# A change to a kernel

A Trainium2 kernel in raw Bass. Each change is traced through the code before it is run; then its result is given, and at the end why.

## The inputs

From the reference program:

~~~python
D_MODEL = 1024
BATCH = 1
SEQ = 256
DEPTH = 1
DEC_BATCH = 8
DEC_SEQ = 16
PAST_LEN = 512
CHUNK = 64
Q_BLOCK = 128
TOK_BLOCK = 128
EPS = 1e-6
H_A = 8
KVH_A = 2
GRP_A = H_A // KVH_A
DH_A = 64
H_IDX = 8
D_IDX = 64
TOPK_MAX = 256
H_B = 4
DK_B = 64
DV_B = 128
ROT_BASE = 10000.0
W_A = H_A * DH_A
W_B = H_B * DV_B
D_MIX = W_A + W_B
SPLIT_SIZES = (H_A * DH_A, KVH_A * DH_A, KVH_A * DH_A, H_IDX * D_IDX, D_IDX, H_IDX,
               H_B * DK_B, H_B * DK_B, H_B * DV_B, W_B)
D_IN = H_A * DH_A + 2 * KVH_A * DH_A + H_IDX * D_IDX + D_IDX + H_IDX + 2 * H_B * DK_B + H_B * DV_B + W_B
N_KEYS = 128
N_EXPERTS = N_KEYS * N_KEYS
PEER_HEADS = 8
PEER_TOPK = 16
D_PKEY = 256
D_PHALF = D_PKEY // 2
kernel_name = 'hybrid_dsa_retention_peer_stream_step'
_drawn_inputs = setup_inputs
def setup_inputs(seed: int = 0) -> dict:
    key = jax.random.key(seed)
    ks = jax.random.split(key, 16)
    def nrm(k, shape, s):
        return jax.random.normal(k, shape, jnp.float32) * s
    return {
        'x_prompt': nrm(ks[0], (BATCH, SEQ, D_MODEL), 1.0),
        'x_sample': nrm(ks[1], (DEC_BATCH, DEC_SEQ, D_MODEL), 1.0),
        'cache_attn_k': nrm(ks[2], (DEPTH, DEC_BATCH, PAST_LEN, KVH_A, DH_A), 1.0),
        'cache_attn_v': nrm(ks[3], (DEPTH, DEC_BATCH, PAST_LEN, KVH_A, DH_A), 1.0),
        'cache_idx_k': nrm(ks[4], (DEPTH, DEC_BATCH, PAST_LEN, D_IDX), 1.0),
        'state_retention': nrm(ks[5], (DEPTH, DEC_BATCH, H_B, DK_B, DV_B), 0.5),
        'ln1_g': 1.0 + nrm(ks[6], (DEPTH, D_MODEL), 0.02),
        'w_in': nrm(ks[7], (DEPTH, D_MODEL, D_IN), D_MODEL ** -0.5),
        'w_out': nrm(ks[8], (DEPTH, D_MIX, D_MODEL), D_MIX ** -0.5),
        'ln2_g': 1.0 + nrm(ks[9], (DEPTH, D_MODEL), 0.02),
        'peer_w_query': nrm(ks[10], (DEPTH, D_MODEL, PEER_HEADS * D_PKEY), D_MODEL ** -0.5),
        'peer_keys1': nrm(ks[11], (DEPTH, N_KEYS, D_PHALF), D_PHALF ** -0.5),
        'peer_keys2': nrm(ks[12], (DEPTH, N_KEYS, D_PHALF), D_PHALF ** -0.5),
        'peer_u': nrm(ks[13], (DEPTH, N_EXPERTS, D_MODEL), D_MODEL ** -0.5),
        'peer_v': nrm(ks[14], (DEPTH, N_EXPERTS, D_MODEL), PEER_HEADS ** -0.5),
        'ln_final_g': 1.0 + nrm(ks[15], (D_MODEL,), 0.02),
    }
def setup_inputs(seed=0):
    import zlib
    import numpy as np
    out = dict(_drawn_inputs(seed))
    spreads = {}
    factors = {}
    for name, (base, spread) in spreads.items():
        noise = np.random.default_rng([zlib.crc32(name.encode()), seed]).standard_normal(out[name].shape)
        drawn = base * np.exp(spread * noise) if base else spread * noise
        out[name] = jnp.asarray(drawn.astype(out[name].dtype))
    for name, factor in factors.items():
        out[name] = (out[name] * factor).astype(out[name].dtype)
    return out
~~~

## The kernel

This version passes the check below. Parts that the changes do not touch are left out, as marked.

~~~python
from contextlib import ExitStack
import numpy as np
import concourse.bass as bass
from concourse import mybir
F32 = mybir.dt.float32
BF16 = mybir.dt.bfloat16
U32 = mybir.dt.uint32
ALU = mybir.AluOpType
ACT = mybir.ActivationFunctionType
AX = mybir.AxisListType
P = 128
D = 1024
# ... lines 13 to 65 left out
def build(nc, a, o):
    with ExitStack() as ctx:
        def sb(name, shape, dt=F32):
            return ctx.enter_context(nc.sbuf_tensor(name, shape, dt))
        def sem(name):
            return ctx.enter_context(nc.semaphore(name))
        x = sb("x", [P, TILES, D])
        ident = sb("ident", [P, P])
        ident_bf = sb("ident_bf", [P, P], BF16)
        pair = sb("pair", [P, P])
        last_ids = sb("last_ids", [P, 5], U32)
        keysT = sb("keysT", [P, 2, NK])
        ids = sb("ids", [P, RING * KP], U32)
        gates = sb("gates", [P, RING * KP])
        kd = sb("kd", [P, 2 * HB + STREAMS * HB])
        m16 = sb("m16", [P, STEPS])
        half4 = sb("half4", [P, HB])
        zdot = sb("zdot", [P, G])
        zact = sb("zact", [P, G])
        wgt = sb("wgt", [P, G])
        sumsq, ms, rstd = sb("sumsq", [P, 9]), sb("ms", [P, 9]), sb("rstd", [P, 9])
        bn6, mv = sb("bn6", [P, HB, 6]), sb("mv", [P, HB, 2])
        veps, rstd4 = sb("veps", [P, HB]), sb("rstd4", [P, HB])
        rowmax, negmax = sb("rowmax", [P, 8]), sb("negmax", [P, 8])
        esum, resum = sb("esum", [P, 8]), sb("resum", [P, 8])
        top8 = sb("top8", [P, 8])
        below, gsum, rgsum, euler = sb("below", [P, KP]), sb("gsum", [P, 1]), sb("rgsum", [P, 1]), sb("euler", [P, 1])
        rows = sb("rows", [P, G, 2 * D])
        wt = sb("wt", [P, 6, KC * 512])
        masks = sb("masks", [P, 2 * D])
        work = sb("work", [P, 4128])
        keep = sb("keep", [P, 2048])
        root, half_sum = sb("root", [P, 1]), sb("half_sum", [P, 1])
        ps = ctx.enter_context(nc.psum_tensor("ps", [P, 8, 512], F32))
        psf = ps[:, :, :].rearrange("p b n -> p (b n)")
        rowf = rows[:, :, :].rearrange("p g n -> p (g n)")
        wtf = wt[:, :, :].rearrange("p s n -> p (s n)")
# ... lines 103 to 109 stand in the diff
            if k < 0:
                return n % G, n // G + 1, n - G
            s = k % WIDE
            return s, (SWITCH // G if s < G else 0) + k // WIDE + 1, n - G if k < G else n - WIDE
        dmask_a = at(masks, 0, HB * 2 * P).rearrange("p (h i) -> p h i", h=HB)
        cs_a = at(masks, 1536, TILES * 2 * 2 * DK // 2).rearrange("p (t i q d) -> p t i q d", t=TILES, i=2, q=2)
        B = wtf[:, SLOT:3 * SLOT]
        C = wtf[:, 3 * SLOT:4 * SLOT]
        hT12 = at(B, 0, KC * 2 * P).rearrange("p (c t) -> p c t", c=KC)
        kT0 = at(B, 2048, 256).rearrange("p (s t) -> p s t", s=2)
        e8 = at(B, 2304, P)
        bar = at(B, 2432, 2 * P)
        hT0 = at(B, 2688, KC * P).rearrange("p (c t) -> p c t", c=KC)
        hnat = at(work, 0, 2 * D).rearrange("p (b n) -> p b n", b=2)
        g1b = at(work, 2048, D)
        w_kv = at(B, 3712, KC * NKV).rearrange("p (c n) -> p c n", c=KC)
        qiT0 = at(B, 3712, HI * P).rearrange("p (g h t) -> p g h t", h=HI, t=STEPS)
        WZ = 8 * 144
        relu0 = at(B, 6848, HI * P)
        score0 = at(B, 6144, P)
        bias0 = at(B, 6272, 64).bitcast(BF16)
        qaT0 = at(B, 6336, GRP * P).rearrange("p (g t) -> p g t", g=GRP)
        prob0 = at(B, 3712, 8 * P).rearrange("p (j t) -> p j t", j=8)
        probT0 = at(B, 6848, 8 * P)
        mixT0 = at(B, 4736, KC * P).rearrange("p (c t) -> p c t", c=KC)
        rot0 = at(work, 0, 512).rearrange("p (h e d) -> p h e d", h=2 * HB, e=2)
        prod0 = at(work, 512, 512)
        qT0 = at(work, 1536, 256).rearrange("p (s t) -> p s t", s=2)
        am0 = at(work, 1792, 512).rearrange("p (h i) -> p h i", h=HB)
        gs0 = at(work, 2304, 512)
        mixnat0 = at(work, 2816, 512)
        kvnat = (at(x[:, 1, :], 0, NKV), at(x[:, 1, :], NKV, NKV), at(x[:, 2, :], 0, NKV))
        kaT01 = at(x[:, 1, :], 2 * NKV, 2 * P)
        kaT2 = at(x[:, 2, :], NKV, P)
        kiw = at(x[:, 2, :], NKV + P, 2 * P)
        kiT2 = x[64:128, 2, NKV + P + 256:NKV + P + 384]
# ... lines 146 to 249 left out
        half_ms, rooted, rsd_dve = sem("half_ms"), sem("rooted"), sem("rsd_dve")
        q_held, q_moved = sem("q_held"), sem("q_moved")
        ret_out, part_sb = sem("ret_out"), sem("part_sb")
        v_landed = [sem(f"v_landed{i}") for i in range(3)]
        last_set = sem("last_set")
        y_half, half_sqd = sem("y_half"), sem("half_sqd")
        ones_set, gf_ps, gf_set = sem("ones_set"), sem("gf_ps"), sem("gf_set")
        ht_ps, ht_act, ht_dve = sem("ht_ps"), sem("ht_act"), sem("ht_dve")
        kv_ps, kv_sb, qi_ps, qi_sb, qa_ps, qa_sb = (sem(n) for n in ("kv_ps", "kv_sb", "qi_ps", "qi_sb", "qa_ps", "qa_sb"))
        vb_ps, vb_sb, qk_ps, rotated, gb_ps, gb_sb = (sem(n) for n in ("vb_ps", "vb_sb", "qk_ps", "rotated", "gb_ps", "gb_sb"))
        kt_ps, kt_sb, w_ps, wz_zero, wz_set = (sem(n) for n in ("kt_ps", "kt_sb", "w_ps", "wz_zero", "wz_set"))
        dots, relued, summed, scored, biased = (sem(n) for n in ("dots", "relued", "summed", "scored", "biased"))
        sc_ps, smax, expd, pscaled, pt_ps, pt_sb, pv_ps, pv_sb = (sem(n) for n in (
            "sc_ps", "smax", "expd", "pscaled", "pt_ps", "pt_sb", "pv_ps", "pv_sb"))
        rt_ps, rt_sb, s_ps, s_masked, kdec = (sem(n) for n in ("rt_ps", "rt_sb", "s_ps", "s_masked", "kdec"))
        o_ps, o_norm, o_var, o_rstd, sp_ps, sp_sb, ss_ps, ss_sb = (sem(n) for n in (
            "o_ps", "o_norm", "o_var", "o_rstd", "sp_ps", "sp_sb", "ss_ps", "ss_sb"))
        q_twice, qz_zero, qz_set, qz_used, kz_set = (sem(n) for n in ("q_twice", "qz_zero", "qz_set", "qz_used", "kz_set"))
        qzb_zero, qzb_set, sel_set = sem("qzb_zero"), sem("qzb_set"), sem("sel_set")
        mt_ps, mt_sb, wout = sem("mt_ps"), sem("mt_sb"), sem("wout")
        h2t_ps, h2t_act, h2t_dve = sem("h2t_ps"), sem("h2t_act"), sem("h2t_dve")
        q_ps, q_sb, sc2_ps, topped, best_set, gexp, chosen, spread_ps, picked = (sem(n) for n in (
            "q_ps", "q_sb", "sc2_ps", "topped", "best_set", "gexp", "chosen", "spread_ps", "picked"))
        dotted, gelued, weighed, diagd, acc, y_init, y_read, y_out = (sem(n) for n in (
            "dotted", "gelued", "weighed", "diagd", "acc", "y_init", "y_read", "y_out"))
        landed = [sem(f"landed{s}") for s in range(WIDE)]
        chain = sem("dve_chain")
        DOTS, CACHE, OWN = (0, 2), 6, 14
        ATT = (0, 1, 3)
        PT = (0, 1, 5)
        H2_STAT, Y_STAT = (3, 4, 6), (5, 7, 8)
        ATT2 = 154
        Y_BANK = (6, 6, 0)
        Q_LOADS = (0, 1, 2, 3, 2, 1, 0, 3)
        HELD, MOVED = len(Q_LOADS), len(Q_LOADS) + 1
        def q_load(u):
            t, h = divmod(u, HP)
# ... lines 287 to 293 stand in the diff
            return {2: 10, 3: 24, 4: 34, 16: 232, 17: 248}.get(u, 16 * u - 34)
        def top16_at(u):
            return scores_at(u) + 3
        def gate_after(u):
            return top16_at(u) + (9 if u in FAST else 13) + (2 if u >= 16 else 0) if u > 1 else 11
        def spread_at(u):
            return {1: 6, 2: 22, 15: 228, 16: 244}.get(u, 16 * u - 10)
        q_psum, sc_psum = ps[:, 4, 0:256], ps[:, 5, 0:256]
        def spread_psum(u):
            return ps[:, 5 if u else 4, 256:256 + 2 * KP]
        def own(u):
            return slice(u % RING * KP, (u % RING + 1) * KP)
        class Clock:
            now = -1
            def until(self, n):
                while self.now < n:
                    yield
            def tick(self, n, *gens):
                self.now = n
                for gen in gens:
                    next(gen, None)
        block = ctx.enter_context(nc.Block())
        @block.sync
        def _(sp):
            sp.dma_start(x[:, 0, :], a["x"][0]).then_inc(x_in[0], 16)
            sp.dma_start(g1b, a["ln1_g"].partition_broadcast(P)).then_inc(g1_in, 16)
            sp.dma_start(ident[:], a["ident"]).then_inc(ident_in, 16)
            sp.dma_start(w_kv.rearrange("p c n -> p (c n)"), a["w_kv"]).then_inc(w_in["kv"], 16)
            sp.dma_start(x[:, 1, :], a["x"][1]).then_inc(x_in[1], 16)
            sp.dma_start(at(rowf, 0, SLOT), a["w_qi"]).then_inc(w_in["qi"], 16)
            sp.dma_start(x[:, 2, :], a["x"][2]).then_inc(x_in[2], 16)
            for name, dst in (("e8", e8), ("bar", bar), ("pair", pair[:]), ("m16", m16[:]),
                              ("iota", at(work, 4096, 32)), ("kd", kd[:]), ("cs", at(masks, 1536, 384)), ("dmask", at(masks, 0, 1024))):
                sp.dma_start(dst, a[name]).then_inc(small_in, 16)
            sp.dma_start(wt[:, 0, :], a["w_qa"]).then_inc(w_in["qa"], 16)
            for i, name in ((4, "qkb"), (3, "vb"), (5, "gb")):
                sp.dma_start(wt[:, i, :], a["w_" + name]).then_inc(w_in[name], 16)
# ... lines 331 to 334 left out
            def load_q(k):
                if k == 1:
                    sp.wait_ge(qa_ps, 3)
                elif 0 < k < 7:
                    sp.wait_ge(q_ps, [u for u in range(UNITS) if q_load(u) < k][-1] + 1)
# ... lines 340 to 397 left out
            sp.dma_start(gfb[0:1, :], a["ln_final_g"].partition_broadcast(1)).then_inc(gf_in, 16)
            sp.wait_ge(y_out, 2)
            sp.wait_ge(v_landed[2], 16)
            for t in range(2):
                sp.dma_start(o["y"][t], x[:, t, :]).then_inc(y_done, 16)
            sp.wait_ge(y_out, 3)
            sp.dma_start(o["y"][2][:, 512:D], x[:, 2, 512:D]).then_inc(y_done, 16)
            sp.wait_ge(sp_out, 16)
            sp.wait_ge(ss_out, 16)
            sp.wait_ge(y_done, 16 * 4)
        @block.gpsimd
        def _(pool):
            def take_rstd(n):
                pool.wait_ge(msd, n + 1)
                pool.tensor_tensor(rstd[:, n:n + 1], ms[:, n:n + 1], half4[:, 0:1], ALU.pow).then_inc(rsd, 1)
            def group_rstd(t):
                pool.wait_ge(o_var, t + 1)
                pool.tensor_tensor(rstd4[:], veps[:], half4[:], ALU.pow).then_inc(o_rstd, 1)
            pool.memset(euler[:], float(np.e))
            pool.memset(half4[:], -0.5).then_inc(half_set, 1)
            pool.wait_ge(half_set, 1)
            for n in range(TILES):
                take_rstd(n)
            pool.wait_ge(kv_ps, TILES)
            pool.memset(wz, 0.0).then_inc(wz_zero, 1)
            group_rstd(0)
            pool.wait_ge(wout, 2)
            pool.memset(wz, 0.0).then_inc(wz_zero, 1)
            take_rstd(H2_STAT[0])
            def gate_exp(u):
                pool.wait_ge(best_set, u + 1)
                pool.tensor_tensor(ebest[:, u % 2, :], euler[:, 0:1].broadcast_to([P, KP]), below[:], ALU.pow).then_inc(gexp, 1)
            gate_exp(0)
            gates_after = {gate_after(u): u for u in range(1, UNITS)}
            def gather(n):
                s, _, before = ring(n)
# ... lines 434 to 442 stand in the diff
                    pool.wait_ge(acc, before // 2 + 1)
                pool.indirect_dma_start(row[s], None, a["uv"], bass.IndirectOffsetOnAxis(
                    ap=ids[:, own(n // KP).start + n % KP:own(n // KP).start + n % KP + 1], axis=0)).then_inc(landed[s], 16)
            def gather_last():
                first = UNITS * KP - 4
                pool.wait_ge(last_set, 1)
                half = [bass.IndirectOffsetOnAxis(ap=last_ids[:, j:j + 1], axis=0) for j in range(4)]
                quarter = bass.IndirectOffsetOnAxis(ap=last_ids[:, 4:5], axis=0)
                halves = a["uv"].rearrange("n (i d) -> (n i) d", i=2)
                quarters = a["uv"].rearrange("n (i d) -> (n i) d", i=4)
                for j in range(4):
                    s, _, before = ring(first + j)
                    pool.wait_ge(acc, before // 2 + 1)
                    pool.indirect_dma_start(row[s][:, 0:D], None, halves, half[j]).then_inc(landed[s], 16)
                for j in range(3):
                    s = ring(first + j)[0]
                    pool.indirect_dma_start(row[s][:, D:2 * D], None, halves, half[j], element_offset=D).then_inc(v_landed[j // 2], 16)
                for e in range(2):
                    s = ring(first + 3)[0]
                    pool.indirect_dma_start(row[s][:, D + e * 512:D + (e + 1) * 512], None, quarters, quarter,
                                            element_offset=D + e * 512).then_inc(v_landed[1 + e], 16)
            for n in range(UNITS * KP):
                if n < UNITS * KP - 4:
                    gather(n)
                elif n == UNITS * KP - 4:
                    gather_last()
                if n in gates_after:
                    gate_exp(gates_after[n])
                if n == 49:
                    group_rstd(1)
                if n == 50:
                    pool.wait_ge(o_ps, 2)
                    pool.memset(wz, 0.0).then_inc(wz_zero, 1)
                if n == 83:
                    take_rstd(H2_STAT[1])
                if n == 103:
# ... lines 479 to 498 left out
        def _(pe):
# ... lines 500 to 525 left out
            def index_queries(t, bank, i0, i1):
                for i in range(i0, i1):
                    j, c = divmod(i, KC)
                    last = mm(ps[:, bank, j * P:(j + 1) * P], w_qi[:, c, j * P:(j + 1) * P], hT(t, c), c == 0, c == KC - 1)
                if i1 == 4 * KC:
                    last.then_inc(qi_ps, 1)
# ... lines 532 to 540 left out
            index_queries(0, 4, 0, 16)
            norm_t(1)
            index_queries(0, 4, 16, 24)
            norm_t(2)
            index_queries(0, 4, 24, 32)
# ... lines 546 to 685 left out
            def query_part(u, part):
# ... lines 687 to 709 left out
                if part == 7:
                    last.then_inc(q_ps, 1)
# ... lines 712 to 714 left out
            def query_scores(u):
                if u == 0:
                    pe.wait_ge(keys_in, 32)
                if u >= 1:
                    pe.wait_ge(topped, u)
                if u >= 2:
                    pe.wait_ge(picked, u + 1 if u - 1 in AHEAD else u)
                pe.wait_ge(q_sb, u + 1)
                for e in range(2):
                    last = mm(sc_psum[:, e * P:(e + 1) * P], qT[:, u % 2, e, :], keysT[:, e, :])
                last.then_inc(sc2_ps, 1)
# ... lines 726 to 751 left out
                    last = mm(ps[:, Y_BANK[t] + e, :], ident[:], x[:, t, e * 512:(e + 1) * 512], t > 0, False)
                last.then_inc(y_init, 1)
            def add_experts(n, stop=False):
                pe.wait_ge(diagd, n + 2)
                for e in range(2):
                    if n == UNITS * KP - 4 and e == 0:
                        pe.wait_ge(v_landed[0], 32)
                    if n == UNITS * KP - 2:
                        if e == 1:
                            last.then_inc(y_half, 1)
                        pe.wait_ge(v_landed[1 + e], 16 if e else 32)
                    for j in range(2):
                        s = ring(n + j)[0]
                        last = mm(ps[64 * j:64 * j + 64, Y_BANK[n // (HP * KP)] + e, :], diag[s], row[s][:, D + e * 512:D + (e + 1) * 512], n == 0, stop)
                last.then_inc(acc, 1)
                if UNITS * KP - 12 <= n < UNITS * KP - 4:
                    for i in range(13 if n == UNITS * KP - 6 else 5):
                        mm(ps[:, 6, :], ident_bf[:], ident_bf[:].rearrange("p (g t) -> p g t", g=1).broadcast_to([P, 4, P]))
            mm(ps[:, 2, 0:P], e8[64:64 + HI, :], kiw[64:64 + HI, P:2 * P]).then_inc(w_ps, 1)
            h2_t0(0)
            index_queries(1, 6, 0, 3)
            h2_t0(1)
            index_queries(1, 6, 3, 7)
            query(0)
            index_queries(1, 6, 7, 9)
            query_scores(0)
            index_queries(1, 6, 9, 32)
            pe.wait_ge(gb_sb, 1)
            index_queries(2, 7, 0, 4)
            pe.wait_ge(qi_sb, 2)
            pe.wait_ge(wz_set, 2)
            dots_1(0)
            dots_1(1)
            dots_1(2)
            sums_1(0)
            spread_first()
            dots_1(3)
# ... lines 789 to 798 stand in the diff
            add_experts(2)
            pe.wait_ge(scored, 2)
            later_qa(2)
            later_qa(3)
            add_experts(4)
            clock = Clock()
            until = clock.until
            def next_queries():
                for u in range(2, UNITS):
                    yield from until(q_at(u))
                    for part in range(8):
                        query_part(u, part)
                        if part == 7 or part == 3 and u > 3 or part % 2 and u not in HURRIED:
                            yield
            def next_scores():
                for u in range(2, UNITS):
                    yield from until(scores_at(u))
                    query_scores(u)
            def next_spreads():
                for u in range(1, UNITS):
                    yield from until(spread_at(u))
                    spread_out(u)
            PROJECTIONS = ((16, "qkb", 1, 3), (26, "vb", 1, 3), (32, "vb", 2, 2),
                           (36, "gb", 1, 3), (42, "qkb", 2, 2), (48, "gb", 2, 3))
            def projections():
                for start, name, t, bank in PROJECTIONS:
                    yield from until(start)
                    w, s = {"qkb": (w_qkb, qk_ps), "vb": (w_vb, vb_ps), "gb": (w_gb, gb_ps)}[name]
                    if start == 16:
                        pe.wait_ge(expd, 3)
                    if start == 26:
                        pe.wait_ge(rotated, 2)
                    if start == 32:
                        pe.wait_ge(pv_sb, 3)
                    if start == 36:
                        pe.wait_ge(vb_sb, 2)
                    if start == 42:
# ... lines 836 to 940 left out
            def states_2():
                pe.wait_ge(kz_set, 4)
# ... lines 943 to 971 left out
                mm(ps[:, 3 * (b % 2), :], qiT2[r, b, :, :], cki[r, b // 2, :]).then_inc(dots, 1)
            def sums_2(b):
                if b == 0:
                    pe.wait_ge(wz_set, 3)
                pe.wait_ge(relued, CACHE + b + 1)
                mm(ps[:, 2, :], wz[:, b * P:(b + 1) * P], relu2[:, b % 2, :], b == 0, b == 7).then_inc(summed, 1)
            def scores_2(b):
                if b == 0:
                    pe.wait_ge(biased, 3)
                    pe.wait_ge(mt_sb, 3)
                    pe.wait_ge(ss_sb, HB)
                    pe.wait_ge(qzb_set, 2)
                    pe.wait_ge(sel_set, 1)
                else:
                    pe.wait_ge(expd, ATT[2] + b)
                pe.wait_ge(ckv_in[b % 4], 32 * (b // 4 + 1))
                lhs = qzb[:, b, :, :, :]
                mm(ps[:, 0, :], lhs, ckv[b % 4][:, 0:PAST], True, False)
                mm(ps[:, 0, :], selb[:, b, :, :], bias2[:, 0:512], False, True)
                mm(ps[:, 1, 0:P], lhs, kaT2, True, False)
                mm(ps[:, 1, 0:P], selb[:, b, :, :], bias2[:, 512:640], False, True).then_inc(sc_ps, 1)
            def prob_t2(b):
                pe.wait_ge(pscaled, ATT[2] + b + 1)
                if b >= 1:
                    pe.wait_ge(pv_sb, ATT[2] + b)
                for c in range(5):
                    last = tr(psf[:, 1024 + c * P:1024 + (c + 1) * P], prob2[:, b % 2, c * P:(c + 1) * P])
                last.then_inc(pt_ps, 1)
            def values_2(b):
                pe.wait_ge(pt_sb, PT[2] + b + 1)
                for c in range(5):
                    lhs = ckv[b % 4][:, PAST + c * P:PAST + (c + 1) * P] if c < 4 else kvnat[2][:, P:2 * P]
                    last = mm(ps[:, 3, P:2 * P], lhs, probT2[:, c * P:(c + 1) * P], c == 0, c == 4)
                last.then_inc(pv_ps, 1)
            def attention_1():
                yield from until(6)
# ... lines 1008 to 1014 stand in the diff
                yield from until(22)
                values_1(0)
                prob_t1(1)
                yield from until(26)
                values_1(1)
            def twice_1():
                for i in range(4):
                    yield from until(84 + 4 * i)
                    pe.wait_ge(x1_done, 4)
                    if i > 0:
                        pe.wait_ge(h2r_set, i)
                    twice(1, i, 1)
            def index_2():
                yield from until(54)
                pe.wait_ge(rotated, 3)
                mm(ps[:, 2, 0:P], e8[64:64 + HI, :], wT2).then_inc(w_ps, 1)
                for b in range(0, STREAMS, 2):
                    yield from until(70 if b == 4 else 56 + 3 * b)
                    if b > 0:
                        sums_2(b - 2)
                        sums_2(b - 1)
                    dots_2(b)
                    dots_2(b + 1)
                yield from until(80)
                sums_2(6)
                sums_2(7)
                yield from until(84)
                own_dots_2()
                yield from until(88)
                own_sums_2()
            def background():
                yield from attention_1()
                yield from retention_1()
                yield from until(56)
                yield from later_out(1, 3)
            def later_background():
                yield from until(78)
                h2_t(1)
                yield from until(94)
                pe.wait_ge(ret_in, 16)
                pe.wait_ge(relued, OWN + 2)
# ... lines 1056 to 1062 stand in the diff
                yield
                yield from retention_out_2(1)
                yield from until(138)
                yield from states_2()
                for b in range(STREAMS):
                    yield from until(ATT2 + 6 * b)
                    scores_2(b)
                    if b > 0:
                        prob_t2(b - 1)
                        yield from until(ATT2 + 6 * b + 4)
                        values_2(b - 1)
                yield from until(ATT2 + 6 * STREAMS)
                prob_t2(STREAMS - 1)
                yield from until(ATT2 + 6 * STREAMS + 4)
                values_2(STREAMS - 1)
                yield from until(ATT2 + 54)
                yield from later_out(2, 8)
                yield from until(ATT2 + 68)
                h2_t(2)
                yield from until(ATT2 + 74)
                pe.wait_ge(h2t_act, 3)
                pe.wait_ge(h2t_dve, 3)
                twice(2, 0, 0)
                twice(2, 1, 1)
                yield
                twice(2, 2, 2)
                twice(2, 3, 3)
                yield from until(242)
                pe.wait_ge(h2r_set, 8)
                pe.wait_ge(ones_set, 1)
                pe.wait_ge(gf_in, 16)
                for e in range(2):
                    last = mm(ps[:, 2 + e, :], ones, gfb[0:1, e * 512:(e + 1) * 512])
                last.then_inc(gf_ps, 1)
            gens = (next_spreads(), next_scores(), next_queries(), background(), later_background(), index_2(), twice_1(), projections())
            for n in range(0, UNITS * KP, 2):
                if n > 0 and n % (HP * KP) == 0:
# ... lines 1100 to 1104 left out
        def _(act):
# ... lines 1106 to 1127 left out
            def index_queries(t, dst, bank):
                act.wait_ge(qi_ps, t + 1)
                for e in range(2):
                    ins = copy(dst[:, :, e::2, :].rearrange("p g j t -> p j g t"),
                               ps[64 * e:64 * e + 64, bank, :].rearrange("p (j g t) -> p j g t", j=4, g=8))
                return ins
            index_queries(0, qiT0[0:64, :, :, :], 4).then_inc(qi_sb, 1)
# ... lines 1135 to 1159 left out
            def h2_take(t):
# ... lines 1161 to 1163 left out
                if t > 0:
                    act.wait_ge(q_ps, t * HP)
                copy(h2T[:, 0:4, :], bank4(0)).then_inc(h2t_act, 1)
            def take_q(u):
                act.wait_ge(q_ps, u + 1)
                if u >= 2:
                    act.wait_ge(sc2_ps, u - 1)
                copy(qT[:, u % 2, :, :], q_psum.rearrange("p (e t) -> p e t", e=2)).then_inc(q_sb, 1)
            def later_qi():
                index_queries(2, qiT2[64:128, :, :, :], 7)
                for e in range(2):
                    ins = copy(qiT2[0:64, 0::2, e::2, :].rearrange("p g j t -> p j g t"),
                               ps[64 * e:64 * e + 64, 7, :].rearrange("p (j g t) -> p j g t", j=4, g=8)[:, :, 0::2, :])
                ins.then_inc(qi_sb, 1)
            def relu_1(b):
                act.wait_ge(dots, DOTS[1] + b + 1)
                if b >= 2:
                    act.wait_ge(summed, DOTS[1] + b - 1)
                A(relu1[:, b % 2, :], ps[:, (1, 2, 0, 1)[b], :], ACT.Relu).then_inc(relued, 1)
            def twice(t, i, bank):
                act.wait_ge(dup_ps, 4 * t + i - 3)
                copy(h2r[t][:, i // 2, i % 2 * 512:(i % 2 + 1) * 512], ps[:, bank, :]).then_inc(h2r_set, 1)
            def later_qa(b):
                act.wait_ge(qa_ps, b + 2)
                for t in range(2):
                    ins = copy(qaT[t + 1][:, 2 * b:2 * b + 2, :],
                               ps[:, 3 * b, :].rearrange("p (j t s) -> p t j s", j=2, t=2)[:, t, :, :])
                ins.then_inc(qa_sb, 1)
            def exps_1(c):
                act.wait_ge(smax, ATT[1] + c + 1)
                banks = ((1, 2), (0, 3))[c]
                for j in range(4):
                    ins = A(prob1[:, c, j, :], ps[:, banks[j // 2], j % 2 * 256:(j % 2 + 1) * 256], ACT.Exp,
                            bias=negmax[:, 4 * c + j:4 * c + j + 1], scale=DH ** -0.5, accum_out=esum[:, 4 * c + j:4 * c + j + 1])
                ins.then_inc(expd, 1)
            act.wait_ge(x1_done, 2)
            square(H2_STAT[0], x[:, 0, :], h2T.rearrange("p c t -> p (c t)"))
            h2_take(0)
            take_q(0)
            index_queries(1, qiT1[0:64, :, :, :], 6).then_inc(qi_sb, 1)
            relu_1(0)
            relu_1(1)
            relu_1(2)
            relu_1(3)
            later_qi()
            take_q(1)
            clock = Clock()
            until = clock.until
            def weigh(n):
                s = ring(n)[0]
                act.wait_ge(dotted, n + 1)
                A(zacts[s], zdots[s], ACT.Gelu).then_inc(gelued, 1)
                act.wait_ge(gelued, n + 1)
                g = own(n // KP).start + n % KP
                A(wgts[s], zacts[s], ACT.Copy, scale=gates[:, g:g + 1]).then_inc(weighed, 1)
                act.wait_ge(weighed, n + 1)
                A(diag[s], pair[:, 0:64], ACT.Copy, scale=wgts[s]).then_inc(diagd, 1)
            def next_queries():
                for u in range(2, UNITS):
                    yield from until(take_at(u))
                    take_q(u)
            def natural():
                for start, dst, t, bank, s, done, func in ((34, vb, 1, 3, vb_ps, vb_sb, ACT.Copy), (39, vb, 2, 2, vb_ps, vb_sb, ACT.Copy),
                                                           (45, gs, 1, 3, gb_ps, gb_sb, ACT.Silu), (57, gs, 2, 3, gb_ps, gb_sb, ACT.Silu)):
                    yield from until(start)
                    act.wait_ge(s, t + 1)
                    A(dst[t], ps[:, bank, :], func).then_inc(done, 1)
            def prob_t1(c):
                for half, bank in enumerate((1, 2) if c == 0 else (0, 2)):
                    act.wait_ge(pt_ps, PT[1] + 2 * c + half + 1)
                    copy(probT1[:, half, :, :], bank4(bank)).then_inc(pt_sb, 1)
            def values_1(c):
                act.wait_ge(pv_ps, ATT[1] + c + 1)
                copy(mixT[:, 2 * c:2 * c + 2, :], ps[:, 1 + c, 0:256].rearrange("p (g t) -> p g t", g=2)).then_inc(pv_sb, 1)
            def mix_take(t):
                act.wait_ge(mt_ps, t + 1)
                copy(mixT[:, 4:8, :], bank4(0)).then_inc(mt_sb, 1)
            def own_relu_2(b):
                act.wait_ge(dots, OWN + b + 1)
                act.wait_ge(summed, CACHE + STREAMS)
                A(relu2[:, b, :], ps[:, 3 * b, :], ACT.Relu).then_inc(relued, 1)
            def relu_2(b):
                act.wait_ge(dots, CACHE + b + 1)
                if b >= 2:
                    act.wait_ge(summed, CACHE + b - 1)
# ... lines 1249 to 1267 left out
            def background():
# ... lines 1269 to 1289 left out
                mix_take(1)
                for b in range(STREAMS):
                    if b == 6:
                        yield from until(73)
                        act.wait_ge(x1_done, 4)
                        square(H2_STAT[1], x[:, 1, :], h2)
                    yield from until(59 + 6 * (b // 2) + b % 2 + (2 if b in (4, 5) else 0))
                    relu_2(b)
                yield from until(82)
                h2_take(1)
                yield from until(87)
                own_relu_2(0)
                twice(1, 0, 1)
                yield
                own_relu_2(1)
                for i in range(1, 4):
                    yield from until(87 + 4 * i)
                    twice(1, i, 1)
                yield from until(97)
                act.wait_ge(qmask_ps, 1)
                copy(at(B, 3712, 512), ps[:, 3, :]).then_inc(qmask_set, 1)
                yield from until(100)
                act.wait_ge(rotated, 3)
                act.wait_ge(summed, CACHE + STREAMS)
                for b in range(2):
                    copy(rotq2[:, :, b, :, :], rot[2][:, 0:HB, :, :]).then_inc(q_twice, 1)
                yield from until(105)
                act.wait_ge(rt_ps, 3)
                copy(qTd, bank4(0)).then_inc(rt_sb, 1)
                act.wait_ge(rt_ps, 4)
                copy(kTs, ps[:, 1, 0:256].rearrange("p (s t) -> p s t", s=2)).then_inc(rt_sb, 1)
                yield from until(118)
                act.wait_ge(qz_used, HB)
                act.wait_ge(rotated, 3)
                for q in range(4):
                    for e in range(2):
                        for h in range(HB):
# ... lines 1327 to 1336 stand in the diff
                    act.wait_ge(ret_out, e + 1)
                    act.wait_ge(sp_out, 16)
                    copy(out_part2[e], ps[:, 1 + e, :]).then_inc(part_sb, 1)
                    for part in (2 * e, 2 * e + 1):
                        yield
                        if part == 0:
                            act.wait_ge(q_in[0], 16 * 5)
                        for c in (2 * part, 2 * part + 1):
                            ins = copy(moved_q(c), w_q(4)[:, c, :])
                        ins.then_inc(q_moved, 1)
                yield from until(147)
                act.wait_ge(qzb_zero, 1)
                for k in range(KVH):
                    r = slice(64 * k, 64 * k + 64)
                    copy(qzb[r, :, k, :, :], qaT[2][r, :, :].rearrange("p g (b t) -> p b g t", b=STREAMS)).then_inc(qzb_set, 1)
                    yield
                copy(selb, ident_bf[:].rearrange("p (b a t) -> p b a t", b=STREAMS, a=1).broadcast_to(
                    [P, STREAMS, 8, STEPS])).then_inc(sel_set, 1)
                for b in range(STREAMS):
                    yield from until(ATT2 + 5 + 6 * b)
                    exp_2(b)
                    if b > 0:
                        yield from until(ATT2 + 7 + 6 * b)
                        values_2(b - 1)
                    yield from until(ATT2 + 10 + 6 * b)
                    prob_t2(b)
                yield from until(ATT2 + 13 + 6 * (STREAMS - 1))
                values_2(STREAMS - 1)
                yield from until(ATT2 + 61)
                act.wait_ge(x1_done, 6)
                square(H2_STAT[2], x[:, 2, :], h2)
                yield from until(ATT2 + 71)
                h2_take(2)
                for i in range(4):
                    yield from until(ATT2 + 78 + i)
                    twice(2, i, i)
                yield from until(247)
# ... lines 1374 to 1425 left out
        def _(dve):
            V = nc.vector
            count = {}
            def then(ins, s=chain):
                key = s.name
                count[key] = count.get(key, 0) + 1
                ins.then_inc(s, 1)
                dve.wait_ge(s, count[key])
            def across(ins, s=chain):
                key = s.name
                count[key] = n = count.get(key, 0) + 1
# ... lines 1437 to 1439 left out
            def post(ins, s):
                key = s.name
                count[key] = count.get(key, 0) + 1
# ... lines 1443 to 1529 left out
            def h2_take(t):
# ... lines 1531 to 1533 left out
                if t > 0:
                    dve.wait_ge(q_ps, t * HP)
# ... lines 1536 to 1736 left out
                dve.wait_ge(w_ps, 3)
                dve.wait_ge(wz_zero, 3)
                set_weights(wz)
                yield from until(64)
                add_mix(1, 0)
                yield from until(72)
                add_mix(1, 1)
                yield from until(75)
                mean_square(H2_STAT[1])
                yield from until(78)
                normed(h2, H2_STAT[1], 1, g2b, hready)
                yield from until(82)
                h2_take(1)
            def retention_2():
                yield from until(107)
                dve.wait_ge(qz_zero, 1)
                dve.wait_ge(qmask_set, 1)
                dve.wait_ge(dmask_set, 1)
                dve.wait_ge(rt_sb, 3)
                def set_qz(h):
                    if h >= 2:
                        dve.wait_ge(qz_used, h - 1)
                    then(V.tensor_tensor(qz[:, h % 2, :].rearrange("p (q n) -> p q n", q=4)[:, :, 0:2 * STEPS],
                                         qTd[:, h, :].rearrange("p (q n) -> p q n", q=4),
                                         qmask[:, h, :].rearrange("p (q n) -> p q n", q=4), ALU.mult), qz_set)
                set_qz(0)
                set_qz(1)
                yield from until(110)
                dve.wait_ge(s_ps, 3)
                for e in range(2):
                    ins = V.tensor_tensor(am2[:, e::2, :], ps[:, 2 + e, 0:2 * P].rearrange("p (h i) -> p h i", h=2),
                                          dmask_s[:, e::2, :], ALU.mult)
                then(ins, s_masked)
                yield from until(114)
                set_qz(2)
                set_qz(3)
# ... lines 1773 to 1779 stand in the diff
                for h in range(HB):
                    V.scalar_tensor_tensor(s0[:, :, h, :], s0[:, :, h, :], float(np.exp(STEPS * LG[h])),
                                           ps[:, 0:4, h * P:(h + 1) * P], ALU.mult, ALU.add).then_inc(ss_sb, 1)
                    if h == 1:
                        yield
            def index_2():
                yield from until(83)
                dve.wait_ge(summed, CACHE + STREAMS)
                then(V.tensor_copy(score2[:, 0:512], ps[:, 2, :]), scored)
                yield from until(92)
                dve.wait_ge(summed, OWN + 2)
                then(V.tensor_tensor(score2[:, 512:640], ps[:, 2, 0:P], bar[:, P:2 * P], ALU.add), scored)
                yield
                for r in range(0, TOPK[2], 8):
                    if r == 72:
                        yield from until(129)
                    if r == 120:
                        yield from until(145)
                    for part in range(2):
                        yield from score_round(score2, r, TOPK[2], part)
                set_bias(bias2, score2)
            def attend_2():
                for b in range(STREAMS):
                    yield from until(ATT2 + 4 + 6 * b)
                    yield from row_max(ATT[2] + b, [psf[:, 0:640].rearrange("p (j n) -> p j n", j=1)], 0, 1)
                    yield from until(ATT2 + 7 + 6 * b)
                    yield from scale_probs(ATT[2] + b, prob2[:, b % 2:b % 2 + 1, :], 0, 1)
                yield from until(ATT2 + 58)
                add_mix(2, 0)
                yield from until(ATT2 + 60)
                add_mix(2, 1)
                yield from until(ATT2 + 63)
                mean_square(H2_STAT[2])
                yield from until(ATT2 + 67)
                normed(h2, H2_STAT[2], 2, g2b, hready)
                yield from until(ATT2 + 71)
# ... lines 1816 to 1893 left out
    ins = {k: nc.dram_tensor(f"in_{k}", v.shape, mybir.dt.from_np(v.dtype), kind="ExternalInput").ap()
           for k, v in arrays.items()}
# ... lines 1896 to 1909 left out
~~~

## The check

Each version is built for the chip and then run in the instruction-level simulator with its race detector on. The run must end, and the outputs must be finite and agree with the reference within bounds. A version can fail by a data race, a semaphore race, a deadlock, NaN or inf, wrong values, a read of memory that it has not written, or a refusal by the build. The simulator fills memory that was never written with NaN and refuses most reads of bytes that still belong to an earlier tile.

## Change 1, to the kernel above

~~~diff
--- before.py
+++ after.py
@@ -103,7 +103,7 @@
         SLOT = KC * 512
         def at(region, off, n):
             return region[:, off:off + n]
-        PLACE = (4, 5, 6, 7, 0, 1, 2, 3)
+        PLACE = (4, 5, 6, 7, 2, 3, 0, 1)
         row = [rows[:, place, :] for place in PLACE]
         def ring(n):
             k = n - SWITCH
@@ -287,7 +287,7 @@
             return (6, HELD, MOVED, 7)[h // 2] if t == 2 else (0, 3)[t] + h // 2
         AHEAD, HURRIED, FAST = (1, 2, 15, 16), (2, 3, 7, 8, 11, 12, 16), (2, 3, 16, 17, 18)
         def q_at(u):
-            return {2: 8, 3: 10, 4: 20, 7: 72, 8: 88, 11: 136, 12: 148, 16: 226, 17: 230}.get(u, 16 * u - 48)
+            return {2: 8, 3: 14, 4: 22, 7: 72, 8: 88, 11: 136, 12: 148, 16: 226, 17: 230}.get(u, 16 * u - 48)
         def take_at(u):
             return q_at(u) + (3 if u == 2 else 5 if u in HURRIED else 11)
         def scores_at(u):
@@ -434,9 +434,9 @@
                 if n % KP == 0:
                     pool.wait_ge(picked, n // KP + 2 if n else 1)
                 if n == 4:
+                    pool.wait_ge(q_ps, 2)
+                if n == 6:
                     pool.wait_ge(qi_ps, 3)
-                if n == 6:
-                    pool.wait_ge(q_ps, 2)
                 if SWITCH + G <= n < SWITCH + WIDE:
                     pool.wait_ge(wout, 2 * TILES)
                 elif n >= G:
@@ -789,10 +789,11 @@
             sums_1(1)
             sums_1(2)
             sums_1(3)
-            index_queries(2, 7, 4, 32)
             query(1)
+            index_queries(2, 7, 4, 24)
+            query_scores(1)
+            index_queries(2, 7, 24, 32)
             later_qa(0)
-            query_scores(1)
             pe.wait_ge(qi_sb, 3)
             add_experts(0)
             later_qa(1)
@@ -1008,7 +1009,7 @@
                 scores_1(0)
                 yield from until(8)
                 scores_1(1)
-                yield from until(12)
+                yield from until(14)
                 y_start(0)
                 yield from until(18)
                 prob_t1(0)
@@ -1056,7 +1057,7 @@
                 mm(ps[:, 3, :], qtab[:, 0:P], qtab[:, P:P + 512]).then_inc(qmask_ps, 1)
                 yield from until(102)
                 yield from retention_2()
-                yield from until(126)
+                yield from until(124)
                 mix_t(2)
                 yield from until(128)
                 yield from retention_out_2(0)
@@ -1327,10 +1328,10 @@
                             col = (2 + 2 * q + e) * HB + h
                             ins = A(kz[q][:, h, e, :], rot[2][:, HB + h, :, :].rearrange("p e d -> p (e d)"), ACT.Copy,
                                     scale=kd[:, col:col + 1])
-                        if e == 1:
-                            ins.then_inc(kz_set, 1)
-                        yield
-                yield from until(128)
+                        if e == 0 or q == 3:
+                            yield
+                    ins.then_inc(kz_set, 1)
+                yield from until(126)
                 mix_take(2)
                 for e in range(2):
                     yield from until(132 + 4 * e)
@@ -1773,7 +1774,7 @@
                 yield from until(118)
                 dve.wait_ge(qz_used, HB)
                 o_stats(2, 0)
-                yield from until(123)
+                yield from until(121)
                 o_normed(2, 0)
                 yield from until(143)
                 dve.wait_ge(ss_ps, 1)
~~~

### Trace

1. The hunks in diff order.
- `PLACE`: slots 4 to 7 move from places 0,1,2,3 of `rows` to places 2,3,0,1.
- `q_at`: unit 3 moves from 10 to 14, and unit 4 from 20 to 22. This touches `q_psum` (bank 4), and `take_at` follows.
- Pool `gather`: n == 4 now waits `q_ps` 2, and n == 6 waits `qi_ps` 3.
- PE prologue: `query(1)` comes first, then `index_queries(2, 7, 4, 24)`, `query_scores(1)`, `index_queries(2, 7, 24, 32)` and `later_qa(0)`. This touches banks 4, 5 and 7, and `q_ps`, `q_sb`, `sc2_ps` and `qi_ps`.
- PE `y_start(0)`: 12 becomes 14, on banks 6 and 7.
- PE `mix_t(2)`: 126 becomes 124.
- ACT: fewer yields in the `kz` loop, `kz_set` moved out of the `e` loop, and `mix_take(2)` at 126.
- DVE: `o_normed(2, 0)` at 121.

2. `PLACE` and the gather waits. A row holds 2·D = 2048 floats. `at(rowf, 0, SLOT)` takes the query-index weights, and with KC = 8 SLOT is 4096 floats, which is places 0 and 1. Does a gather overwrite those weights too early? Slot 4 is now place 2, slot 5 place 3, slot 6 place 0 and slot 7 place 1. The first gathers into places 0 and 1 are n = 6 and 7, both behind `pool.wait_ge(qi_ps, 3)`. Places 2 and 3 are first hit at n = 4 and 5, behind `pool.wait_ge(q_ps, 2)`. The old version put the same wait on each place, so the pairing of region and wait is kept. It closes on the swapped `if n == 4` and `if n == 6`.

3. Slot identity. `landed[s]`, `diag[s]` and `row[s]` are all indexed by s. The printed consumers in `add_experts` use `row[s]`, so the permutation reaches producer and consumer together. Any direct user of `rows` in the left-out lines cannot be checked.

4. PE prologue, the matmul side. `index_queries(2, 7, i0, i1)` was called with 0..4 earlier. The new calls cover 4..24 and 24..32. With KC = 8, the j values are completed as 0 (i = 0..7), 1, 2 and 3. The split at 24 falls between j = 2 and j = 3, so no accumulation group is open across `query_scores(1)`, and that call writes bank 5, not 7. `if i1 == 4 * KC` is true only for 32, so `qi_ps` still reaches 3 once, now after the last part.

5. PE prologue, the wait side. `query_scores(1)` runs `pe.wait_ge(topped, 1)` and then `pe.wait_ge(q_sb, u + 1)`, which is `q_sb` >= 2. Who raises `q_sb` to 2? The printed increment is in ACT's `take_q`: `copy(qT[:, u % 2, :, :], ...).then_inc(q_sb, 1)`, once per unit. `take_q(0)` gives 1 and `take_q(1)` gives 2.

6. ACT's order before its clock is printed without a gap: `h2_take(0)`, `take_q(0)`, `index_queries(1, qiT1[...], 6)`, `relu_1(0)` to `relu_1(3)`, `later_qi()`, `take_q(1)`. The diff does not touch it. `later_qi()` begins with `index_queries(2, qiT2[64:128, ...], 7)`, whose first line is `act.wait_ge(qi_ps, t + 1)`, that is `qi_ps` >= 3.

7. Values of `qi_ps` at that moment: `index_queries(0, 4, 24, 32)` makes 1, `index_queries(1, 6, 9, 32)` makes 2, and the third comes only from `index_queries(2, 7, 24, 32)`. In the new PE program that call stands behind `query_scores(1)`.

8. Is there another route? PE stands at `q_sb` >= 2 with `q_sb` = 1. ACT stands at `qi_ps` >= 3 with `qi_ps` = 2. ACT takes its waits in program order, and the Trainium skill describes the ScalarE queue as strict FIFO, so `take_q(1)` cannot pass `later_qi()`. TensorE's reorder window pulls only LDWEIGHTS forward, while matmuls stay in program order, so the final index matmuls cannot pass the waiting score matmuls. The two engines wait on each other on every schedule.

9. Was the same shape harmless before? The old order was `index_queries(2, 7, 4, 32)`, which raised `qi_ps` to 3. ACT then ran `later_qi()` and `take_q(1)` after `query(1)` raised `q_ps` to 2, and `query_scores(1)` came last. That order agreed with ACT's. The new one inverts it.

10. Could a race be reported before the stop? `query(1)` now precedes the index matmuls. `take_q(0)` must have read bank 4 before it is rewritten, and that wait would be in the left-out part of `query_part`. The old order had already passed `query_scores(0)`, whose `pe.wait_ge(q_sb, 1)` orders that read, and the new order has too. That closes bank 4 against `take_q(0)`'s read. Pool's gather 4 follows `q_ps` 2 as in step 2, and gather 6 simply joins the blocked engines.

11. `q_at` and `y_start(0)`. Unit 3 is in `HURRIED`, so all its parts go at tick 14 and `take_at(3)` is 19, before `scores_at(3)` = 24. Unit 4 yields at parts 1, 3, 5 and 7, at ticks 22, 24, 26 and 28; its take is at 33 and its scores at 34. The order holds. `y_start(0)` at 14 accumulates onto the bank that `add_experts(0)` began, since its start flag `t > 0` is False; addition order is free there.

12. The `kz` loop. `ins.then_inc(kz_set, 1)` runs once for each q, giving 4, which matches `pe.wait_ge(kz_set, 4)`. For q = 3 a yield falls between issuing `ins` and attaching the increment, but the increment still belongs to that same instruction. Yields drop from 8 to 5, so the loop leaves from tick 118 in time for `until(126)`.

13. `mix_t(2)` at 124 follows `o_normed(2, 0)` at 121 with the spacing of 3 kept, and `mix_take(2)` keeps its `mt_ps` wait. The body of `mix_t` is left out, so its bank order is not checked. All of this lies after the prologue and would not be reached.

14. Weighing. The only certain fault is the cycle of steps 5 to 8: PE's `query_scores(1)` needs `q_sb` 2 from `take_q(1)`, which stands behind `later_qi()`, which needs `qi_ps` 3 from PE's `index_queries(2, 7, 24, 32)`, issued after `query_scores(1)`. It is met in the prologue, before any of the rescheduled tick-based work. The forecast is a deadlock.

Verdict before the run: it deadlocks (chance of passing: 3 in 100).

### Result

The version deadlocked.

~~~text
DeadlockException: Deadlock detected!
simulate(): machine quiescent with 64 timeline(s) still parked — deadlock:
  core 0 I-206: parked on SemWait { wait: SyncWait { sync_type: semaphore, id: 173, ant_name: Some("qi_ps"), wait_mode: sem_ge_imm, wait_value: Some(3), wait_reg: None }, receive_overhead_ns: 8 }
  core 0 I-2244: parked on SemWait { wait: SyncWait { sync_type: semaphore, id: 229, ant_name: Some("q_sb"), wait_mode: sem_ge_imm, wait_value: Some(2), wait_reg: None }, receive_overhead_ns: 29 }
  core 0 I-4514: parked on SemWait { wait: SyncWait { sync_type: semaphore, id: 173, ant_name: Some("qi_ps"), wait_mode: sem_ge_imm, wait_value: Some(3), wait_reg: None }, receive_overhead_ns: 8 }
[cut]
~~~

## Trying a fix

Steps 5 to 8 found this cycle. I-206 and I-4514 are parked on `qi_ps` >= 3, I-2244 on `q_sb` >= 2. ACT must run `take_q(1)` before `later_qi()`, matching PE's new order; moving `query_scores(1)` back would undo the change.

~~~diff
--- before.py
+++ after.py
@@ -1207,6 +1207,6 @@
             relu_1(2)
             relu_1(3)
+            take_q(1)
             later_qi()
-            take_q(1)
             clock = Clock()
             until = clock.until
~~~

`take_q(1)` then needs only `q_ps` 2, which `query(1)` raises before the index matmuls, so `q_sb` reaches 2 and PE goes on to raise `qi_ps` to 3. Both semaphore totals stay the same, and bank 7 is still guarded by `qi_sb` 3 before `add_experts(0)`. The remaining risk is a left-out overlay or wait that relied on ACT's old order, or a fault in the later tick changes that the stop hid. Chance of passing: 83 in 100.

The patched version passed the check.

The pass confirms that ACT's order closed the cycle and that the tick changes after it raise no fault in this check; the patched version was not run on a chip. It is a cure: no wait is added, and every hunk of the change stays. "moving `query_scores(1)` back would undo the change" is too strong: it would undo one reordering. Moving it behind `index_queries(2, 7, 24, 32)` would open this cycle too, so ACT's reorder was not the only mend; no run tested that move, or any hunk alone.

## Why change 1 failed

The rule comes from the code: where two engines issue in order, an increment that one waits for must not stand behind a wait whose own increment the first engine issues later.

Before the change PE finished `index_queries(2, 7, 4, 32)` ahead of `query(1)` and `query_scores(1)`, which agreed with ACT's order. A chip would hang too: the Trainium skill gives ScalarE strict FIFO, and lets TensorE pull forward weight loads, not matmuls.

The trace in hindsight. The forecast was right, and steps 5 to 8 decided it. Steps 3, 10, 12 and 13 rested partly on left-out lines: direct users of `rows`, `query_part`, the loop that sets the step of ACT's ticks, and `mix_t`. The patched version keeps all of change 1, and its pass shows no fault there in the simulator.

To carry over. When a blocking call is moved earlier on one engine, find the increment it waits for and list every wait that stands before that increment on the other engine; none may need work now issued behind the moved call.
